# A change to a kernel

A Trainium2 kernel in raw Bass. Each change is traced through the code before it is run; then its result is given, and at the end why.

## The inputs

From the reference program:

~~~python
D_MODEL = 1024
BATCH = 1
SEQ = 512
DEPTH = 2
CHUNK = 64
N_MIXERS = 3
N_FOX = len(range(0, DEPTH, N_MIXERS))
N_SWA = len(range(1, DEPTH, N_MIXERS))
N_RWKV = len(range(2, DEPTH, N_MIXERS))
HEAD_DIM = 64
FOX_HEADS = D_MODEL // HEAD_DIM
FOX_QBLOCK = 128
SWA_Q_HEADS = D_MODEL // HEAD_DIM
SWA_GROUP = 8
SWA_KV_HEADS = SWA_Q_HEADS // SWA_GROUP
SWA_WINDOW = 128
SWA_BAND = SWA_WINDOW // CHUNK
SWA_QKV = (SWA_Q_HEADS + 2 * SWA_KV_HEADS) * HEAD_DIM
RWKV_HEADS = D_MODEL // HEAD_DIM
RWKV_DECAY_LORA = 64
RWKV_A_LORA = 64
RWKV_GATE_LORA = 128
RWKV_GN_EPS = 64e-5
D_FF = 2816
RMS_EPS = 1e-6
kernel_name = "hybrid_fox_swa_rwkv7_macaron"
F32 = jnp.float32
_drawn_inputs = setup_inputs
def setup_inputs(seed: int = 0) -> dict:
    key = jax.random.key(seed)
    ks = iter(jax.random.split(key, 32))
    nrm = lambda shape, s: jax.random.normal(next(ks), shape, F32) * s
    uni = lambda shape, lo, hi: jax.random.uniform(next(ks), shape, F32, lo, hi)
    D, H = D_MODEL, FOX_HEADS
    return {
        "x": nrm((BATCH, SEQ, D), 1.0),
        "norm_g": 1.0 + nrm((DEPTH, 3, D), 0.02),
        "ffn_w_in": nrm((DEPTH, 2, D, 2 * D_FF), D ** -0.5),
        "ffn_w_out": nrm((DEPTH, 2, D_FF, D), D_FF ** -0.5),
        "fox_w_in": nrm((N_FOX, D, 3 * D + H), D ** -0.5),
        "fox_b_f": uni((N_FOX, H), 1.0, 4.0),
        "fox_w_o": nrm((N_FOX, D, D), D ** -0.5),
        "swa_w_in": nrm((N_SWA, D, SWA_QKV), D ** -0.5),
        "swa_b_in": nrm((N_SWA, SWA_QKV), 0.02),
        "swa_sinks": nrm((N_SWA, SWA_Q_HEADS), 1.0),
        "swa_w_o": nrm((N_SWA, D, D), D ** -0.5),
        "rwkv_mu": uni((N_RWKV, 6, D), 0.0, 1.0),
        "rwkv_w_rkv": nrm((N_RWKV, 3, D, D), D ** -0.5),
        "rwkv_w0": uni((N_RWKV, D), -6.0, -1.0),
        "rwkv_w1": nrm((N_RWKV, D, RWKV_DECAY_LORA), 0.1 * D ** -0.5),
        "rwkv_w2": nrm((N_RWKV, RWKV_DECAY_LORA, D), 0.1 * RWKV_DECAY_LORA ** -0.5),
        "rwkv_a0": nrm((N_RWKV, D), 0.1),
        "rwkv_a1": nrm((N_RWKV, D, RWKV_A_LORA), D ** -0.5),
        "rwkv_a2": nrm((N_RWKV, RWKV_A_LORA, D), 0.5 * RWKV_A_LORA ** -0.5),
        "rwkv_g1": nrm((N_RWKV, D, RWKV_GATE_LORA), D ** -0.5),
        "rwkv_g2": nrm((N_RWKV, RWKV_GATE_LORA, D), RWKV_GATE_LORA ** -0.5),
        "rwkv_k_k": 0.85 + nrm((N_RWKV, D), 0.05),
        "rwkv_k_a": 1.0 + nrm((N_RWKV, D), 0.05),
        "rwkv_r_k": nrm((N_RWKV, RWKV_HEADS, HEAD_DIM), 0.1),
        "rwkv_gn_w": 1.0 + nrm((N_RWKV, D), 0.02),
        "rwkv_gn_b": nrm((N_RWKV, D), 0.02),
        "rwkv_w_o": nrm((N_RWKV, D, D), D ** -0.5),
        "final_g": 1.0 + nrm((D,), 0.02),
    }
def setup_inputs(seed=0):
    import zlib
    import numpy as np
    out = dict(_drawn_inputs(seed))
    spreads = {}
    factors = {'norm_g': 2.794, 'swa_b_in': 3.353, 'swa_sinks': 8.0, 'final_g': 3.119}
    for name, (base, spread) in spreads.items():
        noise = np.random.default_rng([zlib.crc32(name.encode()), seed]).standard_normal(out[name].shape)
        drawn = base * np.exp(spread * noise) if base else spread * noise
        out[name] = __import__('jax').numpy.asarray(drawn.astype(out[name].dtype))
    for name, factor in factors.items():
        out[name] = (out[name] * factor).astype(out[name].dtype)
    return out
~~~

## The kernel

This version passes the check below. Parts that the changes do not touch are left out, as marked.

~~~python
from contextlib import ExitStack
import numpy as np
import concourse.bass as bass
from concourse import mybir
F32 = mybir.dt.float32
F32R = mybir.dt.float32r
BF16 = mybir.dt.bfloat16
ALU = mybir.AluOpType
ACT = mybir.ActivationFunctionType
AX_X = mybir.AxisListType.X
P = 128
SEQ = 512
D = 1024
DFF = 2816
HEADS = 16
DH = 64
KV_HEADS = 2
TB = SEQ // P
KB = D // P
FB = DFF // P
PAIRS = HEADS // 2
RMS_EPS = 1e-6
QSCALE = DH ** -0.5
MASKED = -1e30
RAW = 4
SPLIT = 2
UNIT = 1024
LOOK = SPLIT
IN_BODIES = FB // 2
IN_UNITS = 4
OUT_KBS = [range(3 * u, 3 * u + 3) for u in range(6)] + [range(18, 20), range(20, 22)]
OUT_COLS = 3 * 256
OUT_BODIES = 2
WO_KBS = [range(0, 4), range(4, 8)]
FFN_UNITS = IN_BODIES * IN_UNITS + (KB // 2) * len(OUT_KBS)
WO_UNITS = (KB // 2) * len(WO_KBS)
V_UNITS = 8
FOX_UNITS = 1 + V_UNITS + 2 * PAIRS + WO_UNITS
SWA_UNITS = 2 + PAIRS + WO_UNITS
FFN_BASE = [0, FFN_UNITS + FOX_UNITS, 2 * FFN_UNITS + FOX_UNITS, 3 * FFN_UNITS + FOX_UNITS + SWA_UNITS]
MIX_BASE = [FFN_UNITS, 3 * FFN_UNITS + FOX_UNITS]
FOX_BASE, SWA_BASE = MIX_BASE
FOX_KEYS = [(i + 1) * P for i in range(TB)]
FOX_BANK = [2, 2, 3, 4]
FOX_BANK_AT = [0, P, 0, 0]
FOX_P_AT = [sum(FOX_KEYS[:i]) for i in range(TB)]
CHUNK = 64
CHUNKS = SEQ // CHUNK
HALF = CHUNKS // 2
GROUP_PAIRS = PAIRS // KV_HEADS
ORDER = (3, 2, 0, 1)
def build(nc, x, gains, ffn_in, ffn_out, mix_w, fox_b, swa_bq, swa_bk, swa_bv, sinks, y):
    ctx = ExitStack()
    with ctx:
        def sb(name, shape, dt=F32):
            return ctx.enter_context(nc.sbuf_tensor(name, shape, dt))
        def sem(name):
            return ctx.enter_context(nc.semaphore(name))
# ... lines 59 to 63 left out
        V_AT, O_AT, PT_AT, K_AT, Q_AT = 0, 4096, 8192, 9216, 10240
        FOX_Q_AT = [[9216, 9216], [9728, 10240]]
        FOX_K_AT = [10752, 11264]
# ... lines 67 to 97 left out
        esink = sb("esink", [P, 2, CHUNKS])
        rsum = sb("rsum", [P, 2, TB])
        pick = sb("pick", [P, HEADS])
        decay = sb("decay", [P, SEQ], F32R)
        g_scaled_buf, silu_buf, up_buf = (scratch[:, 2 * n * SEQ:2 * (n + 1) * SEQ] for n in range(3))
        prob = [scratch[:, 0:1280], scratch[:, 1280:2560]]
        scaled = scratch[:, 2560:3072]
        wprob = [scratch[:, 0:CHUNKS * P], scratch[:, CHUNKS * P:2 * CHUNKS * P]]
        bank = [ctx.enter_context(nc.psum_tensor(f"bank{b}", [P, 512], F32)) for b in range(8)]
# ... lines 107 to 138 left out
        picked = sem("picked")
# ... lines 140 to 144 left out
        qk_copied = sem("qk_copied")
        qk_ready = sem("qk_ready")
        scored = sem("scored")
        nmax_ready = sem("nmax_ready")
        biases_ready = sem("biases_ready")
        expd = sem("expd")
        rsum_ready = sem("rsum_ready")
        p_ready = sem("p_ready")
        turned = sem("turned")
        pt_hi_ready = sem("pt_hi_ready")
# ... lines 155 to 158 left out
        o_hi_ready = sem("o_hi_ready")
        o_ready = sem("o_ready")
        w_v_scaled = sem("w_v_scaled")
        w_v_biased = sem("w_v_biased")
# ... lines 163 to 191 left out
        y_stored = sem("y_stored")
        def window_q(part, half, par, j):
            a = Q_AT + (j % 2) * CHUNKS * P
            return part[64 * half:64 * half + 64, a:a + CHUNKS * P]\
                .rearrange("p (n par q) -> p n par q", par=2, q=CHUNK)[:, :, par, :]
        def pair_output(b, par):
            return b[0:DH, :].rearrange("p (n par q) -> p n par q", par=2, q=CHUNK)[:, :, par, :]
        def beside(par):
            return slice(64 - 64 * par, 128 - 64 * par)
        def chunks(ap):
            return ap.rearrange("p (n c) -> p n c", c=CHUNK)
        def x_piece(g):
            piece = scratch[:, g * D:(g + 1) * D] if g < 3 else x_last[:, :]
            return piece.rearrange("p (t c) -> p t c", c=256)
        VS_AT = V_AT + SEQ
        def v_heads(t, first, count):
            part = (wide_hi, wide_lo)[t // 2]
            a = V_AT + t % 2 * 2 * D + first * 2 * DH
            return part[:, a:a + count * 2 * DH].rearrange("p (h s c) -> p h s c", s=2, c=DH)
        block = ctx.enter_context(nc.Block())
        def blk(t, m, n=1):
            return t[:, m * SEQ:(m + n) * SEQ]
        def f32(ap):
            return ap.bitcast(F32)
        def dyn(t, start, size=SEQ):
            return t[:, bass.ds(start, size)]
        @block.sync
        def _(sp):
            def load_x(g):
                sp.dma_start(x_piece(g), x.rearrange("(t p) d -> p t d", p=P)[:, :, 2 * g * P:2 * (g + 1) * P])\
                  .then_inc(x_loaded[g], 16)
            def load_small():
                sp.dma_start(bf[:, :], fox_b).then_inc(small_loaded, 16)
                sp.dma_start(bq[:, :], swa_bq).then_inc(small_loaded, 16)
                sp.dma_start(bk[:, :], swa_bk).then_inc(small_loaded, 16)
                sp.dma_start(bv[:, :], swa_bv).then_inc(small_loaded, 16)
                for par in range(2):
                    sp.dma_start(sink[64 * par:64 * par + 64, :], sinks[par:par + 1, :].to_broadcast([64, PAIRS]))\
                      .then_inc(small_loaded, 16)
            def load(slot, src, cols, wait=None):
                if wait is not None:
                    sp.wait_ge(w_ready, wait)
                sp.dma_start(raw[:, slot, 0:cols], src).then_inc(raw_loaded[slot], 16)
            def load_ffn(f):
                base = FFN_BASE[f]
                def load_in(i):
                    for r in range(IN_UNITS):
                        first = f == 0 and type(i) is int
                        load((base + r) % RAW, ffn_in[f, i, r], UNIT,
                             None if first else base + 4 * i + r - RAW + 1)
                        if first:
                            for g in {0: (0,), 1: (1, 2, 3)}.get(r, ()):
                                load_x(g)
                            if r == IN_UNITS - 1:
                                load_small()
# ... lines 247 to 253 left out
            def load_mixer(base, first, units):
                for n in range(units):
                    load((base + n) % RAW, mix_w[first + n], UNIT, base + n - RAW + 1)
# ... lines 257 to 269 left out
        def _(pool):
            def in_turn(k, ins, s):
                ins.then_inc(s, 1)
                pool.wait_ge(s, k)
            in_turn(1, pool.memset(ident[:, :], 0.0), consts_pool)
            in_turn(2, pool.affine_select(out=ident[:, :], in_=ident[:, :], compare_op=ALU.not_equal, fill=1.0,
                                          base=0, pattern=[[-1, P]], channel_multiplier=1), consts_pool)
            in_turn(1, pool.memset(ones[:, :], 1.0), ident_ready)
            in_turn(3, pool.memset(ident_bf[:, :], 0.0), consts_pool)
            in_turn(4, pool.affine_select(out=ident_bf[:, :], in_=ident_bf[:, :], compare_op=ALU.not_equal,
                                          fill=1.0, base=0, pattern=[[-1, P]], channel_multiplier=1), consts_pool)
            in_turn(5, pool.memset(all_masked[:, :], MASKED), consts_pool)
            in_turn(6, pool.memset(f32(decay[:, :]), 0.0), consts_pool)
            in_turn(7, pool.memset(pick[:, :], 0.0), consts_pool)
            for k in range(P // 32):
                in_turn(8 + k, pool.affine_select(out=pick[:, :], in_=pick[:, :], compare_op=ALU.not_equal,
                                                   fill=1.0, base=-32 * k, pattern=[[-1, HEADS]],
                                                   channel_multiplier=1), consts_pool)
            in_turn(1, pool.memset(half[:, :], -0.5), consts)
            def pow_rstd(nn):
                pool.wait_ge(ms_ready, nn + 1)
                in_turn(nn + 1, pool.tensor_tensor(rstd[:, :], ms[:, :], half[:, :], ALU.pow), rstd_ready)
            def fox_pick(t):
                par, j = t % 2, t // 2
                if par == 0 and j >= 1:
                    pool.wait_ge(scored, TB * (t - 1))
                if par == 1 and j >= 2:
                    pool.wait_ge(scored, TB * (t - 3))
                rows, at = beside(par), FOX_Q_AT[par][j % 2]
                pool.tensor_copy(wide_lo[rows, at:at + SEQ],
                                 pick[rows, t:t + 1].to_broadcast([64, SEQ])).then_inc(picked, 1)
            def fox_project_lo(count, j, is_q):
                pool.wait_ge(qk_hi_ready, count)
                for par in range(2):
                    own = slice(64 * par, 64 * par + 64)
                    at = FOX_Q_AT[par][j % 2] if is_q else FOX_K_AT[par]
                    to = wide_lo[own, at:at + SEQ] if is_q else wide_hi[beside(par), at:at + SEQ]
                    last = pool.tensor_tensor(to, scaled[own, :], f32(wide_hi[own, at:at + SEQ]), ALU.subtract)
                last.then_inc(qk_ready, 1)
            def fox_output(t):
                rows = slice(64 * (t % 2), 64 * (t % 2) + 64)
                a = O_AT + t // 2 * SEQ
                pool.wait_ge(o_summed, t + 1)
                pool.tensor_copy(wide_hi[rows, a:a + SEQ], o_parts[rows, 1, :]).then_inc(o_hi_ready, 1)
                pool.wait_ge(o_hi_ready, t + 1)
                pool.tensor_tensor(wide_lo[rows, a:a + SEQ], o_parts[rows, 1, :], f32(wide_hi[rows, a:a + SEQ]),
                                   ALU.subtract).then_inc(o_ready, 1)
            def fox():
                pool.wait_ge(unit_used, FOX_BASE)
                in_turn(12, pool.memset(causal, 0.0), consts_pool)
                in_turn(13, pool.affine_select(out=causal[:, SEQ - P:SEQ], in_=causal[:, SEQ - P:SEQ],
                                               compare_op=ALU.is_ge, fill=MASKED, base=0, pattern=[[-1, P]],
                                               channel_multiplier=1), consts_pool)
                fox_pick(0)
                fox_project_lo(1, 0, True)
                fox_project_lo(2, 0, False)
                for t in range(HEADS + 1):
                    j, b = t // 2, t % 2
                    if t + 1 < HEADS:
                        fox_pick(t + 1)
                    if j + 1 < PAIRS:
                        fox_project_lo(t + 3, j + 1, b == 0)
                    if t:
                        fox_output(t - 1)
            def zero_window_half():
                pool.wait_ge(unit_used, SWA_BASE)
                in_turn(1, pool.memset(f32(wide_lo[64:128, Q_AT:Q_AT + 2 * CHUNKS * P]), 0.0), zeroed)
            pow_rstd(0)
            pow_rstd(1)
            fox()
            pow_rstd(2)
            pow_rstd(3)
            zero_window_half()
            pow_rstd(4)
            pow_rstd(5)
            pow_rstd(6)
        @block.tensor
        def _(pe):
            def products(out, pairs, first, last):
                n = 3 * len(pairs)
                k = 0
                for (a_hi, a_lo), (b_hi, b_lo) in pairs:
                    for a, b in ((a_hi, b_hi), (a_hi, b_lo), (a_lo, b_hi)):
                        mm = pe.matmul(out, a, b, start=first and k == 0, stop=last and k == n - 1)
                        k += 1
                return mm
            def w(slot, a, b):
                return w_hi[:, slot, a:b], w_lo[:, slot, a:b]
            def u(kb):
                return blk(u_hi, kb), blk(u_lo, kb)
            def u_tokens(kb, t):
                a = kb * SEQ + t * P
                return u_hi[:, a:a + P], u_lo[:, a:a + P]
            def wide(a, b):
                return wide_hi[:, a:b], wide_lo[:, a:b]
            def token_sums(nn, b):
                pe.wait_ge(acc_ready, 9 * nn + 9)
                for t in range(TB):
                    mm = pe.matmul(bank[b][:, 2 * t:2 * t + 2], acc[:, t * P:(t + 1) * P], ones[:, 0:2],
                                   start=True, stop=True)
                mm.then_inc(tok_sum, 1)
            def row_sums(nn):
                pe.wait_ge(diag_ready, nn + 1)
                pe.matmul(bank[5][:, :], ones[:, :], diag[:, :], start=True, stop=True).then_inc(row_sum, 1)
            def turn_x(m):
                if m % 2 == 0:
                    pe.wait_ge(x_loaded[m // 2], 16)
                if m >= 4:
                    pe.wait_ge(h_ready, m - 3)
                for t in range(TB):
                    mm = pe.transpose(bank[4 + m % 4][:, t * P:(t + 1) * P],
                                      x_piece(m // 2)[:, t, m % 2 * P:(m % 2 + 1) * P], ident[:, :])
                mm.then_inc(x_turned, 1)
# ... lines 383 to 448 left out
            def mixer_out_stage(n, nn, fill, ready, per_pair):
                for _ in fill:
                    pass
                pe.wait_ge(h_ready, 8 * nn)
                for m in range(2, KB // 2):
                    for _ in out_pair(n, m, ready, per_pair):
                        pass
            def out_stage(base, nn, kbs, at, final_wait=None):
                units = 2 * len(kbs)
                def body(i):
                    for r in range(units):
# ... lines 460 to 462 left out
                        if k == 0:
                            pe.wait_ge(h_ready, 8 * nn + 4 * i + 2 * mp - 2)
                        if final_wait is not None:
                            if r == len(kbs) - 2:
                                pe.wait_ge(a_ready, final_wait)
# ... lines 468 to 476 left out
            def project(n, b, free_at):
                for kb in range(KB):
                    if kb == 0:
                        pe.wait_ge(w_ready, n + 1)
                        if free_at is not None:
                            pe.wait_ge(*free_at)
                    mm = products(bank[b][:, :], [(w(n % SPLIT, kb * P, (kb + 1) * P), u(kb))],
                                  kb == 0, kb == KB - 1)
                    if kb == KB - 1:
                        mm.then_inc(unit_used, 1)
                    yield
            def fox(nn):
# ... lines 489 to 515 left out
                def score(t, i):
                    par, j = t % 2, t // 2
                    q_at = FOX_Q_AT[par][j % 2] + i * P
                    k_at = FOX_K_AT[par]
                    nk = FOX_KEYS[i]
                    out = bank[FOX_BANK[i]][:, FOX_BANK_AT[i]:FOX_BANK_AT[i] + nk]
                    for k, part in enumerate((wide_hi, wide_lo)):
                        mm = pe.matmul(out, part[:, q_at:q_at + P], part[:, k_at:k_at + nk], start=k == 0, stop=k == 1)
                    mm.then_inc(scored, 1)
                def turn(t, kb):
                    at = TB * t + kb
                    if kb == 0:
                        pe.wait_ge(p_ready, t + 1)
                    if at >= 2:
                        pe.wait_ge(pt_ready, at - 1)
                    for k, i in enumerate(range(kb, TB)):
                        a = FOX_P_AT[i] + kb * P
                        mm = pe.transpose(bank[5 + at % 2][:, k * P:(k + 1) * P], prob[t % 2][:, a:a + P],
                                          ident[:, :])
                    mm.then_inc(turned, 1)
# ... lines 536 to 550 left out
                def fillers(n):
                    for m in range(2 * PAIRS):
                        yield from project(n + m, m % 2, (qk_scaled, m - 1) if m >= 2 else None)
                    yield from first_out_pairs(n + 2 * PAIRS, [0] * 7 + [1], (qk_scaled, 2 * PAIRS), o_ready, 2,
                                               (expd, TB * HEADS))
                fill = fillers(n)
                n += 2 * PAIRS + len(WO_KBS)
                AHEAD = 3
# ... lines 559 to 561 left out
                for t in range(HEADS + 1):
# ... lines 563 to 578 left out
                    for s in steps:
                        if s == "f":
                            if fillers in allowed:
                                next(fill, None)
                            fillers += 1
                        elif s[0] == "s":
                            if s[1] == 3:
# ... lines 586 to 589 left out
                                pe.wait_ge(qk_copied, 2 * j + 2)
                                pe.wait_ge(qk_ready, 2 * j + 2)
                            if t:
                                pe.wait_ge(expd, TB * t)
# ... lines 594 to 626 left out
                def turn(j, half):
                    pe.wait_ge(w_p_ready, j + 1)
                    if j:
                        pe.wait_ge(w_pt_ready, 2 * (j - 1) + half + 1)
                    for k in range(HALF):
                        a = (HALF * half + k) * P
                        mm = pe.transpose(bank[4 + half][:, k * P:(k + 1) * P], wprob[j % 2][:, a:a + P], ident[:, :])
                    mm.then_inc(w_turned, 1)
# ... lines 635 to 647 left out
                def fillers(n):
                    for j in range(PAIRS):
                        free_at = (w_q_scaled, j - 1) if j > 1 else (w_k_scaled, 1) if j else None
                        yield from project(n + j, j % 2, free_at)
                    yield from first_out_pairs(n + PAIRS, [0] * 6 + [1, 0], (w_q_scaled, PAIRS), w_o_ready, 2,
                                               (w_expd, CHUNKS * PAIRS))
                fill = fillers(n)
                n += PAIRS + len(WO_KBS)
                def f(steps):
                    for _ in range(steps):
                        next(fill, None)
# ... lines 659 to 712 left out
        def _(act):
            act.dma_start(gain[:, :], gains).then_inc(gain_loaded, 16)
            def split_hi(r, base, cols, count):
                act.wait_ge(raw_loaded[(base + r) % RAW], count)
                slot = (base + r) % SPLIT
                act.activation(w_hi[:, slot, 0:cols], raw[:, (base + r) % RAW, 0:cols], ACT.Copy)\
                   .then_inc(w_hi_ready, 1)
            def split_next(used, base, r, turn_of, cols=UNIT):
                act.wait_ge(unit_used, used)
                q = r + LOOK
                split_hi(q, base, cols, 16 * (turn_of + (base + q) // RAW + 1))
            def scaled_block(nn, i4, r):
                m_at = (i4 + r) * SEQ
                if nn == 6:
                    act.wait_ge(sq_ready, 8 * nn + i4 + r + 1)
                act.wait_ge(h_ready, 8 * nn + i4 + r + 1)
                act.activation(dyn(u_hi if nn < 6 else h, m_at), dyn(h, m_at), ACT.Copy,
                               scale=gain[:, bass.ds(8 * nn + i4 + r, 1)]).then_inc(u_hi_ready, 1)
            def square(i4, r):
                act.activation(sq[:, r % 2, :], dyn(h, (i4 + r) * SEQ), ACT.Square).then_inc(sq_ready, 1)
            def post_pair(nn, i4, r):
                for c in range(2):
                    act.wait_ge(acc_ready, 9 * nn + i4 + r + c)
                    if nn < 6:
                        scaled_block(nn, i4, r + c)
                    else:
                        act.wait_ge(h_ready, 8 * nn + i4 + r + c + 1)
                    square(i4, r + c)
                if nn == 6:
                    for c in range(2):
                        scaled_block(nn, i4, r + c)
# ... lines 744 to 749 left out
            def row_copy(nn):
                act.wait_ge(row_sum, nn + 1)
                act.activation(rstd_row[:, :], bank[5][:, :], ACT.Copy).then_inc(row_ready, 1)
# ... lines 753 to 781 left out
                def body(i):
                    for r in range(units):
                        if first_split and i == 0 and r == 0:
                            continue
                        if not (last and type(i) is int and i == OUT_BODIES - 1 and r + LOOK >= units):
                            split_next(base + units * i + r + 1, base, r, units // RAW * i,
                                       cols if r + LOOK < units else UNIT)
                        if r % len(kbs) == len(kbs) - 1:
                            post_pair(nn, 4 * i, 2 * (r // len(kbs)))
# ... lines 791 to 796 left out
            def step(n):
                split_next(n + 1, n, 0, 0)
            def project_hi(count, j, is_q):
                act.wait_ge(qk_scaled, count)
                for par in range(2):
                    own = slice(64 * par, 64 * par + 64)
                    at = FOX_Q_AT[par][j % 2] if is_q else FOX_K_AT[par]
                    last = act.activation(wide_hi[own, at:at + SEQ], scaled[own, :], ACT.Copy)
                last.then_inc(qk_hi_ready, 1)
            def project_copy(j, is_q):
                for par in range(2):
                    own = slice(64 * par, 64 * par + 64)
                    at = FOX_Q_AT[par][j % 2] if is_q else FOX_K_AT[par]
                    to = wide_hi[beside(par), at:at + SEQ] if is_q else wide_lo[own, at:at + SEQ]
                    last = act.activation(to, scaled[own, :], ACT.Copy)
                last.then_inc(qk_copied, 1)
            def fox(nn):
# ... lines 814 to 850 left out
                for t in range(HEADS + 1):
                    j = t // 2
                    b = t % 2
                    def pt_hi(kb):
                        at = TB * (t - 1) + kb
                        cols = SEQ - kb * P
                        act.wait_ge(turned, at + 1)
                        if at >= 2:
                            act.wait_ge(pv_done, at - 1)
                        a = PT_AT + (at % 2) * SEQ
                        act.activation(wide_hi[:, a:a + cols], bank[5 + at % 2][:, 0:cols], ACT.Copy)\
                           .then_inc(pt_hi_ready, 1)
                    def exp(i):
                        nk = FOX_KEYS[i]
                        act.wait_ge(nmax_ready, TB * t + (TB if i < 2 else ORDER.index(i) + 1))
                        act.activation(prob[b][:, FOX_P_AT[i]:FOX_P_AT[i] + nk],
                                       bank[FOX_BANK[i]][:, FOX_BANK_AT[i]:FOX_BANK_AT[i] + nk], ACT.Exp,
                                       bias=nmax[:, b, i:i + 1], scale=-1.0, accum_out=psum_p[:, b, i:i + 1])\
                           .then_inc(expd, 1)
                    if t:
                        pt_hi(0)
                    if t < HEADS:
                        if t >= 2:
                            act.wait_ge(turned, TB * (t - 1))
                            act.wait_ge(rsum_ready, t - 1)
                        exp(3)
                        exp(2)
# ... lines 878 to 899 left out
            def window_q_hi(j):
                act.wait_ge(w_q_scaled, j + 1)
                for par in range(2):
                    own = slice(64 * par, 64 * par + 64)
                    last = act.activation(window_q(wide_hi, par, par, j), chunks(scaled[own, :]), ACT.Identity,
                                          bias=bq_scaled[own, j:j + 1])
                last.then_inc(w_q_hi_ready, 1)
            def window_q_copy(j):
                for par in range(2):
                    own = slice(64 * par, 64 * par + 64)
                    last = act.activation(window_q(wide_hi, 1 - par, par, j), chunks(scaled[own, :]), ACT.Identity,
                                          bias=bq_scaled[own, j:j + 1])
                last.then_inc(w_q_copied, 1)
            def window_k_hi(g):
                act.wait_ge(w_k_scaled, 1)
                own, a = slice(64 * g, 64 * g + 64), K_AT + g * SEQ
                last = act.activation(wide_hi[0:64, a:a + SEQ], sq[own, 1, :], ACT.Identity, bias=bk[own, :])
                if g:
                    last = act.activation(wide_lo[own, a:a + SEQ], sq[own, 1, :], ACT.Identity, bias=bk[own, :])
                last.then_inc(w_k_hi_ready, 1)
            def window_v_hi():
                act.wait_ge(w_v_turned, 1)
                act.activation(wide_hi[:, V_AT:V_AT + SEQ], bank[7][:, :], ACT.Copy).then_inc(w_v_hi_ready, 1)
                act.wait_ge(w_v_hi_ready, 1)
                act.activation(wide_hi[0:64, VS_AT:VS_AT + 3 * P], f32(wide_hi[64:128, V_AT:V_AT + 3 * P]), ACT.Copy)
                act.activation(wide_hi[64:128, VS_AT:VS_AT + 3 * P], f32(wide_hi[0:64, V_AT + P:V_AT + 4 * P]),
                               ACT.Copy).then_inc(v_moved_hi, 1)
# ... lines 927 to 940 left out
                    def exps(half):
                        act.wait_ge(w_nmax_ready, 2 * j + half + 1)
                        if half == 0 and j >= 2:
                            act.wait_ge(w_turned, 2 * (j - 1))
                            act.wait_ge(w_rsum_ready, j - 1)
                        for c in range(HALF * half, HALF * (half + 1)):
                            act.activation(wprob[b][:, c * P:(c + 1) * P],
                                           bank[2 + half][:, (c % HALF) * P:(c % HALF + 1) * P], ACT.Exp,
                                           bias=wmax[:, b, c:c + 1], accum_out=wsum[:, b, c:c + 1])\
                               .then_inc(w_expd, 1)
                    def pt_hi(half):
                        act.wait_ge(w_turned, 2 * (j - 1) + half + 1)
                        if j >= 2:
                            act.wait_ge(w_pv_done, 2 * (j - 2) + half + 1)
                        a = PT_AT + half * SEQ
                        act.activation(wide_hi[:, a:a + SEQ], bank[4 + half][:, :], ACT.Copy)\
                           .then_inc(w_pt_hi_ready, 1)
                    def o_hi(j, half):
                        act.wait_ge(w_pv_done, 2 * j + half + 1)
                        a = O_AT + j * SEQ + half * HALF * CHUNK
                        for par in range(2):
                            last = act.activation(chunks(wide_hi[64 * par:64 * par + 64, a:a + HALF * CHUNK]),
                                                  pair_output(bank[6 + half], par), ACT.Copy)
                        last.then_inc(w_o_hi_ready, 1)
# ... lines 965 to 1006 left out
        def _(dve):
            def split_lo(n_mod, count, cols=UNIT):
                dve.wait_ge(w_hi_ready, count)
                s, r = n_mod % SPLIT, n_mod % RAW
                dve.tensor_tensor(w_lo[:, s, 0:cols], raw[:, r, 0:cols], f32(w_hi[:, s, 0:cols]),
                                  ALU.subtract).then_inc(w_ready, 1)
            def residual(i4, r, src, scale):
                m_at = (i4 + r) * SEQ
                dve.scalar_tensor_tensor(out=dyn(h, m_at), in0=src, scalar=scale, in1=dyn(h, m_at),
                                         op0=ALU.mult, op1=ALU.add).then_inc(h_ready, 1)
            def scaled_lo(nn, i4, r):
                m_at = (i4 + r) * SEQ
                dve.wait_ge(u_hi_ready, 8 * nn + i4 + r + 1)
                dve.scalar_tensor_tensor(out=dyn(u_lo, m_at), in0=dyn(h, m_at),
                                         scalar=gain[:, bass.ds(8 * nn + i4 + r, 1)],
                                         in1=f32(dyn(u_hi, m_at)), op0=ALU.mult, op1=ALU.subtract)\
                   .then_inc(u_ready, 1)
            def add_squares(nn, i4, r):
                dve.wait_ge(sq_ready, 8 * nn + i4 + r + 1)
                dve.wait_ge(acc_ready, 9 * nn + i4 + r + 1)
                dve.tensor_tensor(acc[:, :], acc[:, :], sq[:, r % 2, :], ALU.add).then_inc(acc_ready, 1)
            def mean_squares(nn, b):
                dve.wait_ge(tok_sum, nn + 1)
                dve.tensor_scalar(ms[:, :], bank[b][:, 0:2 * TB].rearrange("p (t two) -> p t two", two=2)[:, :, 0],
                                  1.0 / D, RMS_EPS, ALU.mult, ALU.add).then_inc(ms_ready, 1)
                if nn < 6:
                    dve.memset(acc[:, :], 0.0).then_inc(acc_ready, 1)
            def diagonals(nn):
                dve.wait_ge(rstd_ready, nn + 1)
                for t in range(TB):
                    last = dve.tensor_scalar(diag[:, t * P:(t + 1) * P], ident[:, :], rstd[:, t:t + 1], None,
                                             ALU.mult)
                last.then_inc(diag_ready, 1)
            dve.memset(acc[:, :], 0.0).then_inc(acc_ready, 1)
# ... lines 1041 to 1052 left out
            def ffn(f, nn, last):
                base = FFN_BASE[f]
                def in_body(i):
                    first = type(i) is int
                    for r in range(IN_UNITS):
# ... lines 1058 to 1061 left out
                        if f == 0 and first and r == 3:
                            dve.wait_ge(small_loaded, 16 * 6)
                            dve.tensor_scalar(nsink[:, :], sink[:, :], -1.0, None, ALU.mult)
                            dve.tensor_scalar(bq_scaled[:, :], bq[:, :], QSCALE, None, ALU.mult)\
                               .then_inc(biases_ready, 1)
                        if first and r == 1:
                            mean_squares(nn, 5)
                            diagonals(nn)
                        if r == (2 if first else 1):
# ... lines 1071 to 1073 left out
                            for c in range(2):
                                dve.tensor_tensor(g_scaled_buf[:, c * SEQ:(c + 1) * SEQ], bank[c][:, :],
                                                  rstd_row[:, :], ALU.mult).then_inc(gate_scaled, 1)
                        if r == 3:
                            dve.wait_ge(unit_used, base + 4 * i + 4)
                            for c in range(2):
                                dve.tensor_tensor(up_buf[:, c * SEQ:(c + 1) * SEQ], bank[2 + c][:, :],
                                                  rstd_row[:, :], ALU.mult).then_inc(up_scaled, 1)
                            for c in range(2):
                                up = up_buf[:, c * SEQ:(c + 1) * SEQ]
                                dve.wait_ge(silu_ready, FB * f + 2 * i + c + 1)
                                dve.wait_ge(up_scaled, FB * f + 2 * i + c + 1)
                                dve.tensor_tensor(up, up, silu_buf[:, c * SEQ:(c + 1) * SEQ], ALU.mult)\
                                   .then_inc(prod_ready, 1)
                            for c in range(2):
# ... lines 1089 to 1122 left out
            def step(n):
                split_lo(n + LOOK, n + LOOK + 1)
            def fox(nn):
# ... lines 1126 to 1134 left out
                dve.wait_ge(unit_used, FOX_BASE + 2)
                dve.tensor_tensor(x0, bank[4][0:HEADS, :], rstd_row[0:HEADS, :], ALU.mult).then_inc(f_chain, 1)
                dve.wait_ge(f_chain, 1)
                dve.tensor_scalar(x0, x0, bf[:, 0:1], None, ALU.add).then_inc(f_chain, 1)
                dve.wait_ge(f_chain, 2)
                dve.scalar_tensor_tensor(out=x1, in0=x0, scalar=-1.0, in1=x0, op0=ALU.mult, op1=ALU.max)\
                   .then_inc(f_chain, 1)
                dve.tensor_scalar(x3, x0, 0.0, None, ALU.min).then_inc(f_chain, 1)
                for k in range(1, V_UNITS):
                    step(n)
                    if k == 1:
# ... lines 1146 to 1150 left out
                        dve.wait_ge(f_chain, 6)
                        dve.tensor_tensor_scan(x0, x3, x2, 0.0, ALU.mult, ALU.add).then_inc(f_chain, 1)
                    if k == 2:
                        dve.wait_ge(f_act, 3)
# ... lines 1155 to 1157 left out
                    if k % 4 == 3:
                        for t in range(TB):
                            dve.wait_ge(v_hi_ready, TB * (k // 4) + t + 1)
                            v = v_heads(t, 8 * (k // 4), 8)
                            dve.scalar_tensor_tensor(out=v[:, :, 1, :],
                                                     in0=bank[4 * (k // 4) + t].rearrange("p (h c) -> p h c", c=DH),
                                                     scalar=rstd[:, t:t + 1], in1=f32(v[:, :, 0, :]),
                                                     op0=ALU.mult, op1=ALU.subtract).then_inc(v_ready, 1)
                def project_scaled(n, is_q, count):
                    if count:
                        dve.wait_ge(qk_ready, count)
                        dve.wait_ge(qk_copied, count)
                    dve.wait_ge(unit_used, n + 1)
                    if is_q:
                        dve.scalar_tensor_tensor(out=scaled, in0=bank[0][:, :], scalar=QSCALE, in1=rstd_row[:, :],
                                                 op0=ALU.mult, op1=ALU.mult).then_inc(qk_scaled, 1)
                    else:
                        dve.tensor_tensor(scaled, bank[1][:, :], rstd_row[:, :], ALU.mult).then_inc(qk_scaled, 1)
                for k in range(2):
                    step(n)
                    project_scaled(n, k == 0, k)
                    n += 1
                for t in range(HEADS + 1):
                    j = t // 2
                    b = t % 2
                    def pt_lo(kb):
                        at = TB * (t - 1) + kb
                        cols = SEQ - kb * P
                        a = PT_AT + (at % 2) * SEQ
                        dve.wait_ge(pt_hi_ready, at + 1)
                        dve.tensor_tensor(wide_lo[:, a:a + cols], bank[5 + at % 2][:, 0:cols],
                                          f32(wide_hi[:, a:a + cols]), ALU.subtract).then_inc(pt_ready, 1)
                    def row_max(i):
                        dve.wait_ge(scored, TB * t + (TB if i < 2 else ORDER.index(i) + 1))
                        s_i = bank[FOX_BANK[i]][:, FOX_BANK_AT[i]:FOX_BANK_AT[i] + FOX_KEYS[i]]
                        dve.tensor_tensor_reduce(out=s_i, in0=s_i, in1=causal[:, SEQ - FOX_KEYS[i]:SEQ], scale=-1.0,
                                                 scalar=-MASKED, op0=ALU.add, op1=ALU.min,
                                                 accum_out=nmax[:, b, i:i + 1]).then_inc(nmax_ready, 1)
                    if t < HEADS:
                        if t >= 2:
                            dve.wait_ge(expd, TB * (t - 1))
                        row_max(3)
                        row_max(2)
                    if t:
                        pt_lo(0)
                    if t < HEADS:
                        row_max(0)
                        row_max(1)
                    if j + 1 < PAIRS:
                        project_scaled(n, b == 0, t + 2)
                    if t:
                        pt_lo(1)
                        pt_lo(2)
                        pt_lo(3)
                    if t < HEADS:
                        dve.wait_ge(expd, TB * (t + 1))
                        dve.reciprocal(rsum[:, b, :], psum_p[:, b, :]).then_inc(rsum_ready, 1)
                        dve.wait_ge(rsum_ready, t + 1)
                        for i in ORDER:
                            part = prob[b][:, FOX_P_AT[i]:FOX_P_AT[i] + FOX_KEYS[i]]
                            last = dve.tensor_scalar(part, part, rsum[:, b, i:i + 1], None, ALU.mult)
                        last.then_inc(p_ready, 1)
                    if t:
                        rows = slice(64 * ((t - 1) % 2), 64 * ((t - 1) % 2) + 64)
                        dve.wait_ge(o_lower, t)
                        if t >= 3:
                            dve.wait_ge(o_ready, t - 2)
                        dve.tensor_tensor(o_parts[rows, 1, :], bank[7][0:DH, :], o_parts[0:DH, 0, :], ALU.add)\
                           .then_inc(o_summed, 1)
                    if j + 1 < PAIRS or t == HEADS - 1:
                        step(n)
                        n += 1
                out_stage(n - 1, nn + 1, WO_KBS, 1.0, UNIT, first_split=True)
            def window_q_lo(j):
                dve.wait_ge(w_q_hi_ready, j + 1)
                for par in range(2):
                    own = slice(64 * par, 64 * par + 64)
                    last = dve.scalar_tensor_tensor(out=window_q(wide_lo, 0, par, j), in0=chunks(scaled[own, :]),
                                                    scalar=bq_scaled[own, j:j + 1],
                                                    in1=f32(window_q(wide_hi, par, par, j)),
                                                    op0=ALU.add, op1=ALU.subtract)
                last.then_inc(w_q_ready, 1)
            def window_k_lo(g):
                dve.wait_ge(w_k_hi_ready, g + 1)
                own, a = slice(64 * g, 64 * g + 64), K_AT + g * SEQ
                dve.scalar_tensor_tensor(out=wide_hi[64:128, a:a + SEQ], in0=sq[own, 1, :], scalar=bk[own, :],
                                         in1=f32((wide_lo if g else wide_hi)[own, a:a + SEQ]),
                                         op0=ALU.add, op1=ALU.subtract).then_inc(w_k_ready, 1)
            def window_v_lo():
                dve.wait_ge(w_v_hi_ready, 1)
                dve.tensor_tensor(wide_lo[:, V_AT:V_AT + SEQ], bank[7][:, :], f32(wide_hi[:, V_AT:V_AT + SEQ]),
                                  ALU.subtract).then_inc(w_v_ready, 1)
                dve.wait_ge(w_v_ready, 1)
                dve.wait_ge(v_moved_hi, 1)
                dve.tensor_copy(wide_lo[0:64, VS_AT:VS_AT + 3 * P], f32(wide_lo[64:128, V_AT:V_AT + 3 * P]))
                dve.tensor_copy(wide_lo[64:128, VS_AT:VS_AT + 3 * P], f32(wide_lo[0:64, V_AT + P:V_AT + 4 * P]))\
                   .then_inc(v_moved, 1)
            def window(nn):
                n = SWA_BASE
                for _ in range(2):
                    step(n)
                    n += 1
                mean_squares(nn, 5)
                diagonals(nn)
                dve.wait_ge(biases_ready, 1)
                dve.wait_ge(row_ready, nn + 1)
                def project_scaled(n, j):
                    if j:
                        dve.wait_ge(w_q_copied, j)
                        dve.wait_ge(w_q_ready, j)
                    dve.wait_ge(unit_used, n + 1)
                    dve.scalar_tensor_tensor(out=scaled, in0=bank[j % 2][:, :], scalar=QSCALE, in1=rstd_row[:, :],
                                             op0=ALU.mult, op1=ALU.mult).then_inc(w_q_scaled, 1)
                dve.tensor_tensor(sq[:, 1, :], bank[1][:, :], rstd_row[:, :], ALU.mult).then_inc(w_k_scaled, 1)
                project_scaled(n, 0)
                dve.tensor_tensor(sq[:, 0, :], bank[2][:, :], rstd_row[:, :], ALU.mult).then_inc(w_v_scaled, 1)
                window_k_lo(0)
                window_q_lo(0)
                dve.wait_ge(w_v_scaled, 1)
                dve.tensor_scalar(sq[:, 0, :], sq[:, 0, :], bv[:, 0:1], None, ALU.add).then_inc(w_v_biased, 1)
                step(n)
                n += 1
                for j in range(PAIRS + 1):
                    b = j % 2
                    def row_max(half):
                        if half == 0 and j >= 2:
                            dve.wait_ge(w_esink_ready, j - 1)
                        dve.wait_ge(w_scored, 2 * j + half + 1)
                        part = wmax[:, b, HALF * half:HALF * (half + 1)]
                        dve.tensor_reduce(part, bank[2 + half][:, :].rearrange("p (n k) -> p n k", k=P),
                                          AX_X, ALU.max, negate=True).then_inc(w_maxed, 1)
                        dve.wait_ge(w_maxed, 2 * j + half + 1)
                        dve.tensor_scalar(part, part, nsink[:, j:j + 1], None, ALU.min).then_inc(w_nmax_ready, 1)
                    def pt_lo(half):
                        a = PT_AT + half * SEQ
                        dve.wait_ge(w_pt_hi_ready, 2 * (j - 1) + half + 1)
                        dve.tensor_tensor(wide_lo[:, a:a + SEQ], bank[4 + half][:, :], f32(wide_hi[:, a:a + SEQ]),
                                          ALU.subtract).then_inc(w_pt_ready, 1)
                    def o_lo(j, half):
                        a = O_AT + j * SEQ + half * HALF * CHUNK
                        dve.wait_ge(w_o_hi_ready, 2 * j + half + 1)
                        for par in range(2):
                            rows = slice(64 * par, 64 * par + 64)
                            last = dve.tensor_tensor(chunks(wide_lo[rows, a:a + HALF * CHUNK]),
                                                     pair_output(bank[6 + half], par),
                                                     chunks(f32(wide_hi[rows, a:a + HALF * CHUNK])), ALU.subtract)
                        last.then_inc(w_o_ready, 1)
# ... lines 1305 to 1320 left out
                    if j < PAIRS:
# ... lines 1322 to 1327 left out
                        dve.wait_ge(w_rsum_ready, j + 1)
                        part = wprob[b].rearrange("p (n k) -> p n k", k=P)
                        dve.tensor_tensor(part, part, wrsum[:, b, :].unsqueeze(2).to_broadcast([P, CHUNKS, P]),
                                          ALU.mult).then_inc(w_p_ready, 1)
                        step(n)
                        n += 1
# ... lines 1334 to 1348 left out
            for n in range(0, 2 * TB, 2):
                t = n % TB
                dve.wait_ge(y_turned, n + 1)
                dve.tensor_scalar(raw[:, n // 2, 0:512], bank[n][:, :], rstd[:, t:t + 1], None, ALU.mult)\
                   .then_inc(y_scaled_dve, 1)
def lay_out(inputs):
    a = {k: np.asarray(v) for k, v in inputs.items()}
    kb, pad = KB, np.zeros
    def columns(w, n):
        return w.reshape(kb, P, n, P).transpose(2, 1, 0, 3).reshape(n, P, UNIT)
    def wo(w):
        return w.reshape(2, 4, P, KB // 2, 256).transpose(3, 0, 2, 1, 4).reshape(WO_UNITS, P, UNIT)
# ... lines 1361 to 1389 left out
def kernel(**inputs):
    import concourse.bacc as bacc
    from concourse.bass_utils import run_bass_kernel_spmd
    nc = bacc.Bacc("TRN2", target_bir_lowering=False, num_devices=1)
    arrays = {k: np.ascontiguousarray(v) for k, v in lay_out(inputs).items()}
    args = {k: nc.dram_tensor(k + "_dram", v.shape, mybir.dt.from_np(v.dtype), kind="ExternalInput").ap()
            for k, v in arrays.items()}
    y = nc.dram_tensor("y_dram", (SEQ, D), F32, kind="ExternalOutput").ap()
    build(nc, y=y, **args)
    r = run_bass_kernel_spmd(nc, [{k + "_dram": v for k, v in arrays.items()}], core_ids=[0])
    return r.results[0]["y_dram"].reshape(1, SEQ, D)
~~~

## The check

Each version is built for the chip and then run in the instruction-level simulator with its race detector on. The run must end, and the outputs must be finite and agree with the reference within bounds. A version can fail by a data race, a semaphore race, a deadlock, NaN or inf, wrong values, a read of memory that it has not written, or a refusal by the build. The simulator fills memory that was never written with NaN and refuses most reads of bytes that still belong to an earlier tile.

## Change 1, to the kernel above

~~~diff
--- before.py
+++ after.py
@@ -331,6 +331,16 @@
                         fox_project_lo(t + 3, j + 1, b == 0)
                     if t:
                         fox_output(t - 1)
+                    if t < HEADS:
+                        pool.wait_ge(rsum_ready, t + 1)
+                        if t:
+                            pool.wait_ge(o_ready, t)
+                        pool.wait_ge(qk_ready, min(t + 3, 2 * PAIRS))
+                        for i in ORDER:
+                            part = prob[t % 2][:, FOX_P_AT[i]:FOX_P_AT[i] + FOX_KEYS[i]]
+                            last = pool.tensor_scalar(part, part, rsum[:, t % 2, i:i + 1], None, ALU.mult)
+                        last.then_inc(p_ready, 1)
+                        pool.wait_ge(p_ready, t + 1)
             def zero_window_half():
                 pool.wait_ge(unit_used, SWA_BASE)
                 in_turn(1, pool.memset(f32(wide_lo[64:128, Q_AT:Q_AT + 2 * CHUNKS * P]), 0.0), zeroed)
@@ -1212,11 +1222,6 @@
                     if t < HEADS:
                         dve.wait_ge(expd, TB * (t + 1))
                         dve.reciprocal(rsum[:, b, :], psum_p[:, b, :]).then_inc(rsum_ready, 1)
-                        dve.wait_ge(rsum_ready, t + 1)
-                        for i in ORDER:
-                            part = prob[b][:, FOX_P_AT[i]:FOX_P_AT[i] + FOX_KEYS[i]]
-                            last = dve.tensor_scalar(part, part, rsum[:, b, i:i + 1], None, ALU.mult)
-                        last.then_inc(p_ready, 1)
                     if t:
                         rows = slice(64 * ((t - 1) % 2), 64 * ((t - 1) % 2) + 64)
                         dve.wait_ge(o_lower, t)
~~~

### Trace

1. The diff has two hunks.
 - Pool `fox()`: for t < 16 it adds waits on `rsum_ready`, `o_ready` and `qk_ready`, four in-place `tensor_scalar` over `prob[t % 2]` (SBUF scratch) scaled by `rsum[:, t % 2, i:i + 1]`, an increment of `p_ready`, and a wait on it.
 - DVE `fox`: it removes the wait `rsum_ready, t + 1`, the same four multiplies and the same increment. `reciprocal` into `rsum[:, b, :]` stays.

2. Operands. Each instruction has one SBUF input, an SBUF output and a `[P,1]` fp32 scalar. No PSUM is touched, so the Trainium skill's rule that GpSimd has no PSUM access is respected. `FOX_P_AT` is 0, 128, 384, 768 with widths 128, 256, 384, 512, ending at 1280, the width of `prob`. The arithmetic is the same product.

3. Does Pool read finished exponentials? ACT's four `exp` add 4 to `expd`. DVE runs `dve.wait_ge(expd, TB * (t + 1))`, then `reciprocal(...).then_inc(rsum_ready, 1)`. Pool waits `rsum_ready, t + 1`: at t=0 that is 1, at t=7 it is 8, at t=15 it is 16. Both `prob` and `rsum` are therefore written before Pool reads them, and that wait closes the question.

4. Does `p_ready` cover all four multiplies? Only the last carries the increment. The Trainium skill's GPSIMD page says core k starts instruction N+1 once its share of N is finished, and that completion needs all eight cores. Completion of the last hence covers the earlier three on every core. The four pieces are disjoint, and each core handles its own partitions, so no cross-core read exists. The sole increment of `p_ready` in the printed code is now Pool's; `pe.wait_ge(p_ready, t + 1)` meets 1 through 16.

5. Was the removed DVE wait guarding `rsum` reuse? `reciprocal` at t+2 overwrites the slot that Pool reads at t. It needs `expd` at 4(t+3). ACT's exponentials for t+2 first wait `turned, TB * (t + 1)`. Those transposes of head t follow `p_ready, t + 1`, so they follow Pool's multiplies. For t=0 and t+2=2, `turned >= 4` stands before `exp(3)`. The same chain protects `prob[0]` from being rewritten early. `psum_p` is guarded by ACT's `rsum_ready, t - 1`, which DVE still increments after reading. No later DVE instruction printed in the loop reads `rsum`, so the removed wait has nothing left to guard.

6. Do the new Pool waits hang? `qk_ready` starts with two increments; iteration t adds one for t=0..13 as `j + 1 < PAIRS`. At t=0 the wait is 3, which was just issued; at t=13 it is 16; at t=14 and 15 the minimum holds 16. `o_ready, t`: `fox_output(t - 1)` has just made the count t. Both are Pool's own earlier work.

7. Does Pool's position close a cycle? At t, Pool needs `qk_hi_ready, t + 3`, then `o_summed, t`, before scaling head t. DVE at t issues `project_scaled`, `reciprocal`, and then `o_summed` after `o_lower, t`. `o_lower` concerns head t-1, whose `p_ready, t` came from Pool's iteration t-1. DVE's `o_ready, t - 2` comes from Pool's iteration t-2.

8. First trip: at t=0 Pool needs DVE's third projection, whose `qk_ready, 2` came before the loop. Middle trip: at t=7 it needs `qk_hi_ready` 10 and `o_summed` 7, and head 6 was released by `p_ready` 7. Last trip: at t=15 no projection remains; it needs `o_summed` 15 and `rsum_ready` 16. At t=16 only `fox_output(15)` runs, with DVE's `o_summed` 16 following head 15's transposes.

9. Could scoring be starved? Head t=2j needs `qk_ready, 2j + 2`, made in Pool's iteration t-1 before that iteration scales. `fox_pick(t)` also stands at the head of iteration t-1. For t+1=8, the pick waits `scored, 28`, heads through 6, already issued. Neither needs a later scaling.

10. One dependency stays partly unseen: `p_ready, t + 1` formerly preceded DVE's `o_summed` for head t-1 and now follows it. A PE order placing `turn(t, 0)` ahead of the last product of head t-1 would cycle. PE's `steps` and ACT's projection positions are left out. The printed ACT and DVE loops handle head t-1 in iteration t, with a seventeenth trip for head 15, which fits PE finishing head t-1 within iteration t.

11. Later scratch users follow the last transposes, because the output stage depends on `o_ready`. In the printed code nothing new bypasses that.

12. Forecast: a pass is expected. The riskiest access is Pool's in-place write of `prob`, closed before by `rsum_ready, t + 1` and after by `p_ready` and `turned`. The residual risk is a deadlock through the unseen PE order of step 10.

Verdict before the run: it passes the check (chance of passing: 80 in 100).

### Result

The version passed the check. It also gave the right result on a Trainium2 chip.

## Why change 1 passed

A near version failed with a data race:

~~~text
RaceCondition: Serialization hazard (Pool instruction with Q7 core 4 reading SBUF partitions 64-79 then Pool instruction with Q7 core 0 reading SBUF partitions 64-79): the earlier instruction is Pool instruction #34 and engine Pool is only synchronized with Pool instructions through #30 when the current instruction issues; two Q7 cores both reading, or both writing, the same 16 SBUF partitions at the same time can corrupt data and hang the Pool engine (seen on trn2 hardware). Make the Pool engine wait for the earlier instruction's completion before it issues the current one.
Earlier instruction:
[cut]
~~~

From that version to this one:

~~~diff
--- before.py
+++ after.py
@@ -341,4 +341,5 @@
                             last = pool.tensor_scalar(part, part, rsum[:, t % 2, i:i + 1], None, ALU.mult)
                         last.then_inc(p_ready, 1)
+                        pool.wait_ge(p_ready, t + 1)
             def zero_window_half():
                 pool.wait_ge(unit_used, SWA_BASE)
~~~

The riskiest place is the boundary between two trips of Pool's `fox()`. Trip t ends with four multiplies on `prob[t % 2]`, which start at partition 0. Trip t+1 opens with `fox_pick(t + 2)`, whose rows are `beside(par)`. For even heads, such as `fox_pick(2)`, that is partitions 64-127.

The deciding rule combines the message with the settled core numbering: Q7 cores count from the operand's start, so partitions 64-79 belong to core 4 in the multiply and to core 0 in the pick. Two cores that both read, or both write, those partitions must be separated by a wait or an explicit drain. The GPSIMD page says consecutive Pool instructions are no barrier.

`pool.wait_ge(p_ready, t + 1)` is that wait. Without it the near version failed with core 4 and then core 0 reading 64-79, Pool being synchronized only through #30 while the earlier instruction is #34. The last of four multiplies against the next pick is the likely pair; the message as printed names no lines.

On the other side, the multiplies of trip t wait for `qk_ready` and, if t > 0, `o_ready`, the increments of Pool's own preceding half-width work. Earlier, DVE did these multiplies, so Pool's cores never met them. The chip run passed.

The trace in hindsight. The forecast was right, but the trace did not reach the line that decides it: step 1 lists the wait on `p_ready`, and no later step says what it prevents.

Step 4: "each core handles its own partitions, so no cross-core read exists" holds among the four multiplies, which all start at 0, but is false for the Pool instructions beside them: `fox_pick(2)` starts at 64, so its core 0 reads the same partitions, 64-79, as core 4 of a multiply. Step 12 credits `p_ready` and `turned` with protecting `prob` and leaves this hazard out.

The counts in steps 5 to 9 recount correctly. Step 10 rested on the left-out PE `steps`, step 11 on the left-out output stage; the pass settles step 10's deadlock doubt.

To carry over. When work moves to Pool, compare the start partitions of each new instruction with those of its Pool neighbours, across the loop's back edge too.
